# A change to a kernel

A Trainium2 kernel in raw Bass. Each change is traced through the code before it is run; then its result is given, and at the end why.

## The inputs

From the reference program:

~~~python
D_MODEL = 1024
BATCH = 1
SEQ = 1024
DEPTH = 1
ROPE_THETA = 10000.0
NORM_EPS = 1e-6
Q_BLOCK = 128
DIFF_HEADS = 4
DIFF_HEAD_DIM = 64
DIFF_V_DIM = 2 * DIFF_HEAD_DIM
DIFF_WIDTH = DIFF_HEADS * DIFF_V_DIM
DIFF_QK_COLS = DIFF_HEADS * 2 * DIFF_HEAD_DIM
MLA_HEADS = 4
MLA_NOPE = 128
MLA_ROPE = 64
MLA_V = 128
MLA_Q_RANK = 384
MLA_KV_RANK = 256
MLA_WIDTH = MLA_HEADS * MLA_V
SPLIT_SIZES = (DIFF_QK_COLS, DIFF_QK_COLS, DIFF_WIDTH, DIFF_WIDTH,
               MLA_Q_RANK, MLA_KV_RANK, MLA_ROPE, MLA_WIDTH,
               D_MODEL, D_MODEL)
IN_COLS = sum(SPLIT_SIZES)
HEAD_DIM = 64
D_ATTN = D_MODEL // 2
D_RWKV = D_MODEL - D_ATTN
D_MIX = D_ATTN + D_RWKV
N_ATTN_HEADS = D_ATTN // HEAD_DIM
N_RWKV_HEADS = D_RWKV // HEAD_DIM
DILATED_BRANCHES = ((128, 1), (512, 4), (2048, 16))
LORA_DECAY = 32
LORA_AAA = 32
LORA_MV = 32
LORA_GATE = 96
D_FF = 4 * D_MODEL
GN_EPS = 64e-5
N_SHIFT = 3 * D_RWKV + LORA_DECAY + LORA_AAA + LORA_GATE
def setup_inputs(seed=0):
    out = dict(first_inputs(seed))
    for name, value in second_inputs(seed + 1).items():
        if name != "x":
            out[name + "_2"] = value
    return out
def setup_inputs(seed=0):
    import zlib
    import numpy as np
    out = dict(_drawn_inputs(seed))
    spreads = {}
    factors = {'diff_lambda_q1': 5.049,
     'diff_lambda_k1': 3.657,
     'diff_lambda_q2': 8.0,
     'mla_q_norm': 8.0,
     'mla_kv_norm': 8.0,
     'decay_up_2': 5.228,
     'aaa_a0_2': 3.783,
     'gn_w_2': 3.47,
     'gn_b_2': 8.0}
    for name, (base, spread) in spreads.items():
        noise = np.random.default_rng([zlib.crc32(name.encode()), seed]).standard_normal(out[name].shape)
        drawn = base * np.exp(spread * noise) if base else spread * noise
        out[name] = __import__('jax').numpy.asarray(drawn.astype(out[name].dtype))
    for name, factor in factors.items():
        out[name] = (out[name] * factor).astype(out[name].dtype)
    return out
~~~

## The kernel

This version passes the check below. Parts that the changes do not touch are left out, as marked.

~~~python
import concourse.bass as bass
from concourse import mybir
from concourse.alu_op_type import AluOpType as ALU
from contextlib import ExitStack
import math
import numpy as np
F32 = mybir.dt.float32
F32R = mybir.dt.float32r
I32 = mybir.dt.int32
ACT = mybir.ActivationFunctionType
AX = mybir.AxisListType
S = 1024
# ... lines 13 to 34 left out
    def then_inc(self, handle, by):
        return self
class Engine:
    def __init__(self, e):
        self.e, self.seen, self.none = e, {}, Nothing()
    def wait_ge(self, handle, value):
        if self.e is not None and self.seen.get(handle.name, 0) < value:
            self.seen[handle.name] = value
            self.e.wait_ge(handle, value)
    def tt(self, out, a, b, op):
        return self.e.tensor_tensor(out, a, b, op) if self.e else self.none
    def ts(self, out, a, s1, op0, s2=None, op1=None):
        if not self.e:
            return self.none
        return self.e.tensor_scalar(out, a, s1, None, op0) if op1 is None else self.e.tensor_scalar(out, a, s1, s2, op0, op1)
    def stt(self, out, a, s, b, op0, op1):
        return self.e.scalar_tensor_tensor(out, a, s, b, op0, op1) if self.e else self.none
# ... lines 52 to 59 left out
    def recip(self, out, a):
        return self.e.reciprocal(out, a) if self.e else self.none
# ... lines 62 to 65 left out
    def act(self, out, a, f, bias=0.0, scale=1.0, acc=None):
        if not self.e:
            return self.none
        if acc is None:
            return self.e.activation(out, a, f, bias=bias, scale=scale)
        return self.e.activation(out, a, f, bias=bias, scale=scale, accum_out=acc)
    def mm(self, out, l, r, start, stop):
        return self.e.matmul(out, l, r, start=start, stop=stop) if self.e else self.none
    def tr(self, out, a, ident):
        return self.e.transpose(out, a, ident) if self.e else self.none
# ... lines 76 to 79 left out
        self.lanes, self.at, self.mark, self.last = lanes, 0, {}, [None] * len(lanes)
    def restart(self):
        self.at, self.last = 0, [None] * len(self.lanes)
# ... lines 83 to 113 left out
def constants():
    f = np.float32
    c = {}
    c["ident"] = np.eye(128, dtype=f)
    q = np.arange(128)
    caus = np.zeros((128, 1024), f)
    caus[:, 896:] = np.where(q[None, :] <= q[:, None], 0.0, FAR)
    c["caus"] = caus
    u, r, col = (q % 32)[:, None], (q // 32)[:, None], np.arange(448)[None, :]
    dist = np.where(col < 192, 4 * u - 4 * col + 896, 128 + 4 * u + r - (col - 192))
    cnt = ((dist >= 0) & (dist <= 128)).astype(int)
    cnt += (dist >= 0) & (dist % 4 == 0) & (dist <= 512)
    cnt += (dist >= 0) & (dist % 16 == 0)
    c["dil"] = np.where(cnt > 0, -np.log(np.maximum(cnt, 1)), FAR).astype(f)
    t, s_ = (q % 64)[:, None], np.arange(64)[None, :]
    masks = []
    for l in range(6):
# ... lines 131 to 137 stand in the diff
    c["hsel"] = hs
    rs = np.ones((128, 1024), f)
    rs[:, ::64] = 0
    c["reset"] = rs
    inv = (10000.0 ** (-np.arange(0, 64, 2, dtype=np.float64) / 64)).astype(f)
    c["invf"] = np.broadcast_to(inv, (128, 32)).copy()
    return c
def bass_rows(row, n):
    return row.to_broadcast([n, row.shape[1]])
def bc(ap, n):
    return ap.unsqueeze(2).to_broadcast([ap.shape[0], ap.shape[1], n])
# ... lines 149 to 153 left out
        self.plan, self.at, self.upto, self.info, self.done_by = [], {}, {}, {}, {}
# ... lines 155 to 165 left out
        self.at, self.upto, self.loaded, self.extra, self.extra_raw, self.extra_place = {}, {}, 0, {}, {}, []
# ... lines 167 to 254 left out
    at = lambda f, t: f(t) if 0 <= t < 8 else iter(())
    for t in range(12):
        together(at(first, t), at(second, t - 1), at(chain, t - 2), at(norm, t - 3), at(late, t - 4), early(t) if t > 8 else iter(()))
SPLITS = {9: (((0, 1), (1, 1), (2, 1)), ("w0", (3, 1)), ((4, 1), (5, 1)), ((6, 1), "w1"), ((7, 1),), (), ()),
# ... lines 259 to 263 left out
def program(nc, a, out):
    ctx = ExitStack()
    with ctx, nc.allow_non_contiguous_dma(reason="small vectors onto partitions"):
# ... lines 267 to 278 left out
        Bk = [PS[:, 512 * b:512 * b + 512] for b in range(8)]
# ... lines 280 to 284 left out
        load = Loads([signal(f"load{i}", 16) for i in range(6)])
# ... lines 286 to 288 left out
        mm_done, tr_done, sc_done, pv_done = signal("mm_done"), signal("tr_done"), signal("sc_done"), signal("pv_done")
# ... lines 290 to 301 left out
        el_dve, el_act = signal("el_dve"), signal("el_act")
# ... lines 303 to 305 left out
        m_hi, m_lo, added, added_last, relu_out, squared, u_hi, u_lo = (
            signal(n) for n in ("m_hi", "m_lo", "added", "added_last", "relu_out", "squared", "u_hi", "u_lo"))
        top = [0]
        def take(n):
            top[0] += n
            return C[:, top[0] - n:top[0]]
        ident = take(128)
        MASK = take(1024)
# ... lines 314 to 319 stand in the diff
        trig = take(512)
        cosT, sinT = trig[:, 0:256], trig[:, 256:512]
        st = take(512)
        g_q, g_kv, g_sub = take(3), take(2), take(1)
        g_att = take(4)
        posi, posf = take(8), take(8)
        lamv = take(8)
        mu_c, w0_c, a0_c, kk_c, ka_c, rk_c = take(14), take(4), take(4), take(4), take(4), take(4)
# ... lines 328 to 347 left out
        def stat(name, n):
            if name not in columns:
                at = columns.get("at", 0)
                at = 0 if at + n > 512 else at
                columns[name], columns["at"] = at, at + n
            return st[:, columns[name]:columns[name] + n]
# ... lines 354 to 391 left out
        free = [[] for _ in range(8)]
        def wait_all(e, marks):
            for m in marks:
                e.wait_ge(*m)
# ... lines 396 to 420 left out
        def pe_half(pe, key, unit, m, s_, last, waits=()):
# ... lines 422 to 443 left out
        def pe_turn(pe, key, src, n, waits, banks, freed):
            for j0 in range(0, n, 4):
                m = min(4, n - j0)
                b = bank[(*key, j0)] = banks.next()
                wait_all(pe, free[b] + waits + [load["ident"]])
                for j in range(m):
                    i = pe.tr(Bk[b][:, 128 * j:128 * j + 128], src[:, (j0 + j) * 128:(j0 + j + 1) * 128], ident)
                i.then_inc(*tr_done(*key, j0))
# ... lines 452 to 455 left out
        def act_turned(act, key, n, dst3, t, lo=0, scale=1.0):
            for j0 in range(0, n, 4):
                act.wait_ge(*tr_done[(*key, j0)])
                m = min(4, n - j0)
                act.act(dst3[:, lo + j0:lo + j0 + m, t * 128:(t + 1) * 128], turned(key, j0, n), ACT.Copy, scale=scale).then_inc(*tr_act(*key, j0))
        def dve_turned(dve, key, n, dst3, t, gain):
            for j0 in range(0, n, 4):
                dve.wait_ge(*tr_done[(*key, j0)])
# ... lines 464 to 466 left out
        def act_parts(act, key, n, t, lo=0, over=()):
            for j0 in range(0, n, 4):
                m = min(4, n - j0)
                wait_all(act, [tr_done[(*key, j0)]] + list(over))
# ... lines 471 to 478 left out
        def act_mean_sq(act, key, x, waits):
# ... lines 480 to 486 left out
            act.act(ss, ss, ACT.Sqrt).then_inc(*ms_root(*key))
        def dve_mean_sq(dve, key):
            ss = stat(("ms", key), 1)
            dve.wait_ge(*ms_sum[key])
            dve.ts(ss, ss, 1.0 / D, ALU.mult, EPS, ALU.add).then_inc(*ms_mean(*key))
            dve.wait_ge(*ms_root[key])
            dve.recip(ss, ss).then_inc(*ms_inv(*key))
# ... lines 494 to 527 left out
        def pe_attention(pe, name, scores, values, waits, outs=(6, 7), beside=None):
# ... lines 529 to 533 left out
            for s in range(n + 3):
# ... lines 535 to 558 left out
                if 2 <= s < n + 2:
                    q = s - 2
                    for m_ in maps_of(name):
                        pe.wait_ge(*(combined[name, q] if name == "diff" else expd[name, q, m_]))
                        at_col = blocks(name, q)
                        for j0, c in groups(name, q):
# ... lines 565 to 569 left out
                            mk.then_inc(*tr_done(name, "p", q, m_, j0))
# ... lines 571 to 574 left out
        def act_attention(act, name, beside=None, before=None):
            n = units(name)
            for s in range(n + 3):
                if 2 <= s < n + 2:
# ... lines 579 to 581 left out
                    for j0, c in groups(name, q):
                        act.wait_ge(*tr_done[name, "p", q, 0, j0])
# ... lines 584 to 597 left out
        def dve_attention(dve, name, waits, output):
            n = units(name)
            wait_all(dve, waits)
            for s in range(n + (4 if name == "diff" else 3)):
# ... lines 602 to 605 left out
                if s < n:
                    N = keys_of(name, s)
                    mn = stat((name, "mn", s), 2)
                    for m_ in range(2):
                        dve.wait_ge(*sc_done[name, s, m_])
                        old = s - 3
                        if old >= 0:
                            dve.wait_ge(*tr_done[name, "p", old, 0 if name == "diff" else m_, groups(name, old)[-1][0]])
# ... lines 614 to 616 left out
                if 1 <= s < n + 1:
# ... lines 618 to 620 left out
                    dve.recip(r, l).then_inc(*inv_sum(name, q))
                    if name == "diff":
                        N = keys_of(name, q)
                        wait_all(dve, [inv_sum[name, q], lam_dve["sum"]])
                        dve.ts(r[:, 1:2], r[:, 1:2], lamv[:, 5:6], ALU.mult, l[:, 0:1], ALU.mult).then_inc(*combined(name, q, "r"))
                        dve.wait_ge(*combined[name, q, "r"])
                        p0, p1 = slot(name, q, 0)[:, 0:N], slot(name, q, 1)[:, 0:N]
                        dve.stt(p0, p1, r[:, 1:2], p0, ALU.mult, ALU.add).then_inc(*combined(name, q))
                if 2 <= s < n + 2 and name != "diff":
# ... lines 630 to 632 left out
                    for j0, c in groups(name, q):
                        dve.wait_ge(*tr_done[name, "p", q, 1, j0])
# ... lines 635 to 693 left out
        TR = WF[:, 4096:12288]
# ... lines 695 to 702 left out
        SIGW, SIGA, SQ, TS = T2, T3, T4, T4
# ... lines 704 to 706 left out
        E4 = TR[:, 6160:7184]
# ... lines 708 to 733 left out
        halves = [slice(0, 512), slice(512, 1024)]
# ... lines 735 to 742 left out
        def at(*key):
            return bank.get(key, 0)
        def tensor(pe):
# ... lines 746 to 1001 left out
            def down(g):
                ws = [W.take(pe, ("down", g, j)) for j in range(2)]
                for t in range(8):
                    for c in range(2):
# ... lines 1006 to 1008 left out
                        for j, (u, wh, wl) in enumerate(ws):
# ... lines 1010 to 1012 left out
                            pe.mm(Bk[b], uh, wh[:, 0, 512 * c:512 * c + 512], j == 0, False)
                            pe.mm(Bk[b], uh, wl[:, 0, 512 * c:512 * c + 512], False, False)
                            m = pe.mm(Bk[b], ul, wh[:, 0, 512 * c:512 * c + 512], False, j == 1)
# ... lines 1016 to 1031 left out
            for t in range(8):
                for c in range(2):
# ... lines 1034 to 1036 left out
                    for i, (u, wh, wl) in enumerate(ws):
# ... lines 1038 to 1041 left out
                        pe.mm(Bk[b], uh, wh[:, 0, 512 * c:512 * c + 512], i == 0, False)
                        pe.mm(Bk[b], uh, wl[:, 0, 512 * c:512 * c + 512], False, False)
                        m = pe.mm(Bk[b], ul, wh[:, 0, 512 * c:512 * c + 512], False, i == 3)
                    m.then_inc(*mm_done(*key))
                    free[b] = [out_dve[key]]
        def pe_streams(pe):
            turn_v = []
            def stream(key, m):
                u = W.take(pe, key)
                for s_ in range(2):
                    free[pe_half(pe, (*key, s_), u, m, s_, s_ == 1)] = [z_mixed[(*key, s_)]]
                    if turn_v:
                        c = turn_v.pop()
                        pe_turn(pe, ("zv", c), TS, 8, [z_mixed["z", 2, c, 1]], allb, lambda j0: tr_act["zv", c, j0])
                    yield
            def streams(p):
                for x in STREAMS[p]:
                    if x == "g":
                        yield from stream(("z", "g"), 96)
                        continue
                    yield from stream(("z", *x), 128)
                    if x[0] == 2:
                        turn_v.append(x[1])
            def mix_rows():
                b = bank["mix", "ss"] = allb.next()
                wait_all(pe, free[b] + [ms_mean["mixa", "squares"], load["hsel"]])
                for t in range(8):
                    m = pe.mm(Bk[b][:, 2 * t:2 * t + 2], mix_sq[0][:, 128 * t:128 * t + 128], hsel, True, True)
                m.then_inc(*mm_done("mix", "ss"))
                free[b] = [ms_mean["mixa", "sum"]]
                yield
                for s_ in range(2):
                    b = bank["mix", "rows", s_] = allb.next()
                    wait_all(pe, free[b] + [ms_inv["mixa"]])
                    for t in range(4):
                        m = pe.tr(Bk[b][:, 128 * t:128 * t + 128], stat("ssa", 8)[:, 4 * s_ + t:4 * s_ + t + 1].to_broadcast([128, 128]), ident)
                    m.then_inc(*tr_done("mix", "rows", s_))
                    free[b] = [tr_dve["mixa", 3, s_]]
                yield
            def by_token(key, src, waits, emptied):
                b = bank[key] = allb.next()
                wait_all(pe, free[b] + waits + [load["hsel"]])
                for t in range(8):
                    m = pe.mm(Bk[b][:, 2 * t:2 * t + 2], src[:, 128 * t:128 * t + 128], hsel, True, True)
                m.then_inc(*mm_done(*key))
                free[b] = [emptied]
            def elements(p):
                for s_ in range(2):
                    for j, what in enumerate("wa"):
                        b = bank["el", what, p, s_] = allb.next()
                        wait_all(pe, free[b] + [load["decay_up"], load["aaa_up"], lw_done["lw"]])
                    for j, what in enumerate("wa"):
                        r = slice(32 * j, 32 * j + 32)
# ... lines 1095 to 1113 stand in the diff
            for _ in stream(("z", "w"), 128):
                pass
            for p in range(6):
                together(streams(p), mix_rows() if p == 0 else elements(p - 1) if p < 5 else iter(()))
        def pe_chunks(pe):
            cross = ((0, 0), (1, 1), (0, 1), (1, 0))
            lo = lambda k: slice(64 * k, 64 * k + 64)
            def crossed(b, f, o=0):
                for j in range(4):
                    for r, c in cross:
                        m = pe.mm(Bk[b + r][lo(c), lo(4 * o + j)], *f(r, c, j), True, True)
                return m
            def straight(b, f, o=0, past=()):
                for k in range(2):
                    if k:
                        wait_all(pe, past)
                    for j in range(4):
                        for c in range(2):
                            m = pe.mm(Bk[b + (c ^ k)][lo(c), lo(4 * o + j)], *f(c, c ^ k, j), True, True)
# ... lines 1133 to 1140 left out
            def level_x(t, l):
# ... lines 1142 to 1146 left out
                for j in range(4):
                    m = pe.tr(Bk[7][:, 128 * j:128 * j + 128], Tt[z][:, 128 * j:128 * j + 128], ident)
# ... lines 1149 to 1155 left out
            def first(t):
                z = t % 2
                b = 2 * z
                wait_pair(b, [el_dve["rho", 3], el_dve["kht", 3], el_dve["kap", 3], el_dve["bet", 3]])
# ... lines 1160 to 1167 left out
                wait_pair(b, [pr_pool["L", t], load["masks"]])
# ... lines 1169 to 1176 left out
            def rows(t, n):
                src = (KAP, BET, KHT)[n]
                wait_all(pe, free[6])
                for p in range(4):
                    m = pe.tr(Bk[6][:, 128 * p:128 * p + 128], src[:, p, 128 * t:128 * t + 128], ident)
# ... lines 1182 to 1252 left out
            def gate(t, b):
                wait_all(pe, free[b] + [load["gate_up"], xg_done["xg"]])
                pe.mm(Bk[b], XG[0:96, 128 * t:128 * t + 128], UPS[0:96, :], True, True).then_inc(*mm_done("gate_up", t))
# ... lines 1256 to 1308 left out
        def scalar(act):
# ... lines 1310 to 1360 left out
            act.act(ssd, ssd, ACT.Sqrt).then_inc(*od_root("root"))
# ... lines 1362 to 1371 left out
            for t in range(8):
# ... lines 1373 to 1376 left out
                act.act(jsq, Bk[at("cq", t)][:, 0:384], ACT.Square, acc=stat("ssq", 8)[:, t:t + 1]).then_inc(*out_act("cq", t))
            W.hi(act, "ckv")
            act.wait_ge(*w_lo[at("kr", "raw")])
            for t in range(8):
# ... lines 1381 to 1384 left out
                act.act(jsq[:, 0:256], Bk[at("ckv", t)][:, 0:256], ACT.Square, acc=stat("ssk", 8)[:, t:t + 1]).then_inc(*out_act("ckv", t))
# ... lines 1386 to 1388 left out
            for name in ("ssq", "ssk"):
                act.wait_ge(*lr_mean[name])
                act.act(stat(name, 8), stat(name, 8), ACT.Sqrt).then_inc(*lr_root(name))
# ... lines 1392 to 1399 left out
            for h in range(4):
                for s_ in range(2):
                    W.hi(act, ("qn", h, s_))
                    act.wait_ge(*mm_done["qn", h, s_])
                    act.act(qM3[:, h, halves[s_]], Bk[at("qn", h, s_)], ACT.Copy, scale=-MLA_SCALE).then_inc(*out_act("qn", h, s_))
# ... lines 1405 to 1409 left out
            for h in range(4):
                for s_ in range(2):
                    W.hi(act, ("kn", h, s_))
                    act.wait_ge(*mm_done["kn", h, s_])
                    act.act(kM3[:, h, halves[s_]], Bk[at("kn", h, s_)], ACT.Copy).then_inc(*out_act("kn", h, s_))
# ... lines 1415 to 1461 left out
            wait_all(act, [store["x1", t] for t in range(8)] + [tr_done["h2", 7, 4]])
# ... lines 1463 to 1469 left out
            for c in range(4):
                W.hi(act, ("k2", c))
                for s_ in range(2):
                    act.wait_ge(*mm_done["k2", c, s_])
                    act.act(kT2[:, c, halves[s_]], Bk[at("k2", c, s_)], ACT.Copy).then_inc(*out_act("k2", c, s_))
# ... lines 1475 to 1505 left out
            wait_all(act, [store["x2", t] for t in range(4)] + [tr_done["h3", t, 4] for t in range(4)])
# ... lines 1507 to 1547 left out
            for c in range(2):
                act.wait_ge(*out_dve["down", 15, 7, c])
                act.act(junk[:, 512 * c:512 * c + 512], FO[:, 7, 512 * c:512 * c + 512], ACT.Square, acc=stat("ffn7", 2)[:, c:c + 1]).then_inc(
                    *ms_sum("ffn", 7, c))
            wait_all(act, [ms_sum["ffn", 7, 1], ms_mean["ffn", 7]])
            ss = stat("ffn7", 2)
            act.act(ss[:, 1:2], ss[:, 1:2], ACT.Sqrt, bias=ss[:, 0:1], scale=1.0 / D).then_inc(*ms_root("ffn", 7))
# ... lines 1555 to 1558 left out
        def act_streams(act):
            count = [0]
            old = {}
            def stream(key, cols, mu):
                W.hi(act, key)
                n = count[0]
                count[0] += 1
                zf = Zf[n % 2]
                for s_ in range(2):
                    W.hi(act, (*key, s_))
                    wait_all(act, [mm_done[(*key, s_)], load["mu"], load["mu_w"], load["mu_g"], zero_dve["pad", n % 2]] + old.get(n - 2, []))
                    act.act(zf[0:cols, 8 + 512 * s_:520 + 512 * s_], Bk[at(*key, s_)][0:cols, :], ACT.Copy, scale=mu).then_inc(*z_out(*key, s_))
                    if turn_v:
                        turned_v(turn_v.pop())
                    yield
                old[n] = [z_mixed[(*key, 1)]]
            turn_v = []
            def turned_v(c):
                for h in range(2):
                    wait_all(act, [tr_done["zv", c, 4 * h]] + ([store["v", c - 1, h]] if c else [mm_done["el", "a", 3, 1]]))
                    act.act(v_ring[h].rearrange("p (t d) -> p t d", t=4), turned(("zv", c), 4 * h, 8), ACT.Copy).then_inc(*tr_act("zv", c, 4 * h))
            def streams(p):
                for x in STREAMS[p]:
                    if x == "g":
                        yield from stream(("z", "g"), 96, mu_c[0:96, 13:14])
                        continue
                    yield from stream(("z", *x), 128, mu_c[:, 4 * x[0] + x[1]:4 * x[0] + x[1] + 1])
                    if x[0] == 2:
                        turn_v.append(x[1])
            def mix_rows():
                ssa = stat("ssa", 8)
                act.wait_ge(*ms_mean["mixa"])
                act.act(ssa, ssa, ACT.Sqrt).then_inc(*ms_root("mixa"))
                yield
            def elements(p):
# ... lines 1594 to 1602 stand in the diff
                    for s_ in range(2):
                        act.wait_ge(*mm_done["el", what, p, s_])
                        act.act(dst[:, halves[s_]], Bk[at("el", what, p, s_)], ACT.Sigmoid, bias=col[:, p:p + 1]).then_inc(*el_act(what, p, s_))
# ... lines 1606 to 1612 stand in the diff
                yield
            for _ in stream(("z", "w"), 64, mu_c[0:64, 12:13]):
                pass
            wait_all(act, [z_mixed["z", "w", 0], z_mixed["z", "w", 1]])
            act.act(LW[0:32, :], LW[0:32, :], ACT.Tanh).then_inc(*lw_done("lw"))
            for p in range(6):
                together(*([streams(p), mix_rows()] if p == 0 else [elements(p - 1), streams(p)] if p < 5 else [streams(p)]))
            wait_all(act, [z_mixed["z", "g", 1], mm_done["el", "a", 3, 1]])
            act.act(XG[0:96, :], TS[0:96, :], ACT.Sigmoid).then_inc(*xg_done("xg"))
        def act_chunks(act):
# ... lines 1623 to 1667 left out
            def chain(t):
                z = t % 2
                yield from (None,) * 6
# ... lines 1671 to 1673 left out
            def norm(t):
                yield from (None,) * 3
                s2 = stat(("gn2", t), 8)
                act.wait_ge(*gn_dve["var", t])
                act.act(s2, s2, ACT.Sqrt).then_inc(*gn_act("root", t))
                yield from (None,) * 4
            def late(t):
                if t < 7:
                    yield from (None,) * 5
# ... lines 1683 to 1709 left out
        def vector(dve):
            def scale_h(t):
                ss = dve_mean_sq(dve, ("h", t))
                wait_all(dve, [table["norm_in"]] + ([tr_done["h", t - 2, 4]] if t > 1 else []))
                dve.stt(x_scaled[t % 2], xr[:, t, :], ss, n_in_row, ALU.mult, ALU.mult).then_inc(*scaled("h", t))
# ... lines 1715 to 1729 left out
            dve.tt(A3, bc(posf, 32), invf.unsqueeze(1).to_broadcast([128, 8, 32]), ALU.mult).then_inc(*table(1))
            MAGIC = 12582912.0
            dve.wait_ge(*table[1])
            dve.ts(tmpB, tmpA, 1.0 / TWO_PI, ALU.mult, MAGIC, ALU.add).then_inc(*table(2))
            dve.wait_ge(*table[2])
            dve.ts(tmpB, tmpB, MAGIC, ALU.subtract).then_inc(*table(3))
            c1 = 6.28125
            c2 = float(np.float32(np.floor((TWO_PI - c1) * 2 ** 21) / 2 ** 21))
            for i, c_ in enumerate((c1, c2, TWO_PI - c1 - c2)):
                dve.wait_ge(*table[3 + i])
                dve.stt(tmpA, tmpB, -c_, tmpA, ALU.mult, ALU.add).then_inc(*table(4 + i))
            PI = 3.1415925
            dve.wait_ge(*table[6])
            dve.ts(tmpB, tmpA, math.pi / 2, ALU.add).then_inc(*table(7))
            dve.wait_ge(*table[7])
            dve.ts(cosT, tmpB, PI, ALU.is_gt).then_inc(*table(8))
            dve.wait_ge(*table[8])
            dve.stt(tmpB, cosT, -TWO_PI, tmpB, ALU.mult, ALU.add).then_inc(*table(9))
            dve.wait_ge(*table[9])
            dve.ts(tmpB, tmpB, PI, ALU.min, -PI, ALU.max).then_inc(*table(10))
            dve.ts(tmpA, tmpA, PI, ALU.min, -PI, ALU.max).then_inc(*table("end"))
# ... lines 1751 to 1775 left out
            dve.tt(lamv[:, 4:5], lamv[:, 3:4], lamv[:, 2:3], ALU.subtract).then_inc(*lam_dve("less"))
            dve.wait_ge(*lam_dve["less"])
            dve.ts(lamv[:, 5:6], lamv[:, 4:5], -LAMBDA_INIT, ALU.add).then_inc(*lam_dve("sum"))
# ... lines 1779 to 1786 left out
            def out_diff(q, i, h, b, r):
                dve.ts(R0[:, h * 1024 + i * 128:h * 1024 + (i + 1) * 128], b[:, 0:128], r[:, 0:1], ALU.mult).then_inc(*att_out("diff", q))
# ... lines 1789 to 1796 left out
            dve.ts(ssd, ssd, 1.0 / 128, ALU.mult, EPS, ALU.add).then_inc(*od_scale("mean"))
            dve.wait_ge(*od_root["root"])
            dve.recip(ssd, ssd).then_inc(*od_scale("inv"))
            dve.wait_ge(*od_scale["inv"])
            dve.ts(ssd, ssd, 1.0 - LAMBDA_INIT, ALU.mult).then_inc(*od_scale("scale"))
# ... lines 1802 to 1819 left out
            for name, n in (("ssq", 384), ("ssk", 256)):
                ss = stat(name, 8)
                dve.wait_ge(*out_act["ckv", 7])
                dve.ts(ss, ss, 1.0 / n, ALU.mult, EPS, ALU.add).then_inc(*lr_mean(name))
                dve.wait_ge(*lr_root[name])
                dve.recip(ss, ss).then_inc(*lr_inv(name))
            dve.wait_ge(*lr_inv["ssk"])
            for t in range(8):
                dve.ts(cqr[:, t, :], cqr[:, t, :], stat("ssq", 8)[:, t:t + 1], ALU.mult).then_inc(*lr_scaled("lq", t))
            wait_all(dve, [load["mla_q_norm"], load["mla_kv_norm"], tr_done["kr", 7, 0]])
# ... lines 1830 to 1867 left out
            def final_line():
                nonlocal fa
                for i, t in line((0, 1, 3), fa):
                    if i == 0:
                        ss = dve_mean_sq(dve, ("final", t))
                        dve.wait_ge(*load["norm_final"])
                        dve.stt(X1[:, t, :], X1[:, t, :], ss, MASK, ALU.mult, ALU.mult).then_inc(*scaled("final", t))
                    elif i == 1:
                        ss = dve_mean_sq(dve, ("h2", t))
                        wait_all(dve, [load["norm_mix_pre"]] + ([tr_done["h2", t - 3, 4]] if t > 2 else []))
                        dve.stt(h2buf[t % 3], X1[:, t, :], ss, g2row, ALU.mult, ALU.mult).then_inc(*scaled("h2", t))
# ... lines 1879 to 1912 left out
            def mix_line():
                nonlocal xa
                for i, t in line((0, 1, 3), xa):
                    if i == 0:
                        ss = dve_mean_sq(dve, ("mix", t))
                        dve.wait_ge(*load["norm_mix_post"])
                        dve.stt(MX[t], MX[t], ss, MASK, ALU.mult, ALU.mult).then_inc(*scaled("mix", t))
                    elif i == 1:
                        ss = dve_mean_sq(dve, ("h3", t))
                        dve.wait_ge(*load["norm_ffn_pre"])
                        dve.stt(MX[t], X2[t], ss, grow, ALU.mult, ALU.mult).then_inc(*scaled("h3", t))
# ... lines 1924 to 1931 left out
            wait_all(dve, [store["x2", t] for t in range(4)] + [tr_done["h3", t, 4] for t in range(4)])
# ... lines 1933 to 1948 left out
            def down(g):
                for j in range(2):
                    W.lo(dve, ("down", g, j))
                for t in range(8):
                    for c in range(2):
# ... lines 1954 to 1956 left out
                        if g == 0:
                            wait_all(dve, [store["x2", k] for k in range(8)] + [tr_done["h3", k, 4] for k in range(8)])
# ... lines 1959 to 1963 left out
            def finish(t):
# ... lines 1965 to 1967 left out
                dve.stt(Y, Y, ss, MASK, ALU.mult, ALU.mult).then_inc(*scaled("ffn", t))
# ... lines 1969 to 1978 left out
            ss = stat("ffn7", 2)
            for t in range(8):
                for c in range(2):
# ... lines 1982 to 1986 left out
                    if t == 7:
                        scaled_half(c)
                        if not c:
                            dve.wait_ge(*ms_sum["ffn", 7, 0])
                            dve.ts(ss[:, 0:1], ss[:, 0:1], 1.0 / D, ALU.mult, EPS, ALU.add).then_inc(*ms_mean("ffn", 7))
            dve.wait_ge(*ms_root["ffn", 7])
            dve.recip(ss[:, 1:2], ss[:, 1:2]).then_inc(*ms_inv("ffn", 7))
            wait_all(dve, [ms_inv["ffn", 7], load["x2", 7]])
            for c in range(2):
                dve.wait_ge(*scaled["ffn", 7, c])
                x = X3[7][:, 512 * c:512 * c + 512]
                dve.stt(x, relu_buf[c], ss[:, 1:2], x, ALU.mult, ALU.add).then_inc(*added_last("ffn", c))
        def dve_streams(dve):
# ... lines 2000 to 2002 left out
            dve.ts(mu_less[:, 0:12], mu_c[:, 0:12], -1.0, ALU.mult, 1.0, ALU.add)
            dve.ts(mu_less[0:64, 12:13], mu_c[0:64, 12:13], -1.0, ALU.mult, 1.0, ALU.add)
            dve.ts(mu_less[0:96, 13:14], mu_c[0:96, 13:14], -1.0, ALU.mult, 1.0, ALU.add)
            dve.ts(ka_less, ka_c, -1.0, ALU.mult, 1.0, ALU.add).then_inc(*zero_dve("less"))
            dve.wait_ge(*zero_dve["less"])
# ... lines 2008 to 2013 left out
            def stream(key, cols, less, dst, waits=()):
                W.lo(dve, key)
                n = count[0]
                count[0] += 1
                for s_ in range(2):
                    W.lo(dve, (*key, s_))
                    wait_all(dve, [z_out[(*key, s_)]] + list(waits))
                    dve.stt(dst[:, halves[s_]], Bk[at(*key, s_)][0:cols, :], less, Zf[n % 2][0:cols, 7 + 512 * s_:519 + 512 * s_],
                            ALU.mult, ALU.add).then_inc(*z_mixed(*key, s_))
                    yield
            def streams(p):
                for x in STREAMS[p]:
                    if x == "g":
                        yield from stream(("z", "g"), 96, mu_less[0:96, 13:14], TS[0:96, :], [tr_done["zv", 3, 4]])
                        continue
                    j, c = x
                    less = mu_less[:, 4 * j + c:4 * j + c + 1]
# ... lines 2031 to 2037 stand in the diff
                dve.red(ssa, Bk[at("mix", "ss")][:, 0:16].rearrange("p (t h) -> p t h", t=8), ALU.add).then_inc(*ms_mean("mixa", "sum"))
                dve.wait_ge(*ms_mean["mixa", "sum"])
                dve.ts(ssa, ssa, 1.0 / 512, ALU.mult, EPS, ALU.add).then_inc(*ms_mean("mixa"))
                dve.wait_ge(*ms_root["mixa"])
                dve.recip(ssa, ssa).then_inc(*ms_inv("mixa"))
                yield
                for s_ in range(2):
                    wait_all(dve, [tr_done["mix", "rows", s_], load["g_att"]])
                    for p in range(4):
                        x = mixA[:, p, halves[s_]]
                        dve.stt(x, x, g_att[:, p:p + 1], Bk[at("mix", "rows", s_)], ALU.mult, ALU.mult).then_inc(*tr_dve("mixa", p, s_))
# ... lines 2049 to 2060 stand in the diff
                dve.tt(b_, h_, b_, ALU.mult).then_inc(*el_dve("kht1", p))
# ... lines 2062 to 2071 stand in the diff
                yield
                wait_all(dve, [el_act["e2", p], el_dve["kap0", p, 1]])
                dve.tt(h_, b_, T1, ALU.mult).then_inc(*el_dve("kht", p))
                dve.wait_ge(*el_dve["kht", p])
                dve.tt(b_, k_, SIGA, ALU.mult).then_inc(*el_dve("b1", p))
                dve.wait_ge(*el_dve["b1", p])
                chunk = lambda x: x.rearrange("p (c n) -> p c n", n=64)
                dve.tt(chunk(k_)[:, :, 1:64], chunk(k_)[:, :, 1:64], chunk(E4)[:, :, 0:63], ALU.mult).then_inc(*el_dve("kap", p))
                dve.tt(b_, b_, T1, ALU.mult).then_inc(*el_dve("bet", p))
                dve.wait_ge(*mm_done["el", "b", p])
                dve.copy(bon3[:, :, 2 * p:2 * p + 2], Bk[at("el", "b", p)][:, 0:16].rearrange("p (t h) -> p t h", t=8)).then_inc(*el_dve("bon", p))
                yield
            for _ in stream(("z", "w"), 64, mu_less[0:64, 12:13], LW[0:64, :]):
# ... lines 2085 to 2087 left out
        def dve_chunks(dve):
# ... lines 2089 to 2095 left out
            def first(t):
                z = t % 2
                wait_all(dve, [load["masks"], pr_pe["lx", t]])
# ... lines 2099 to 2127 left out
            def chain(t):
                z = t % 2
                if t == 0:
                    wait_all(dve, [xg_done["xg"], el_dve["wc", 3]])
# ... lines 2132 to 2155 left out
            def norm(t):
# ... lines 2157 to 2161 left out
                dve.red(s1, y3, ALU.add).then_inc(*gn_dve("sum", t))
                dve.wait_ge(*gn_dve["sum", t])
                dve.ts(s1, s1, 1.0 / 64, ALU.mult).then_inc(*gn_dve("mean", t))
                dve.wait_ge(*gn_dve["mean", t])
                dve.tt(y3, y3, bc(s1, 64), ALU.subtract).then_inc(*gn_dve("less", t))
# ... lines 2167 to 2170 left out
                dve.wait_ge(*(gn_last if t == 7 else gn_pool)["sq", t])
                dve.red(s2, y2, ALU.add).then_inc(*gn_dve("sum2", t))
                dve.wait_ge(*gn_dve["sum2", t])
                dve.ts(s2, s2, 1.0 / 64, ALU.mult, GN_EPS, ALU.add).then_inc(*gn_dve("var", t))
                yield
                dve.wait_ge(*gn_act["root", t])
                dve.recip(s2, s2).then_inc(*gn_dve("inv", t))
                dve.wait_ge(*gn_dve["inv", t])
# ... lines 2179 to 2190 left out
            def gated_out(t, b):
                wait_all(dve, [(gn_last if t == 7 else gn_pool)["all", t], mm_done["gate_up", t]] + ([tr_done["mr", t - 1, 0]] if t else []))
# ... lines 2193 to 2214 left out
        def norm_fast(e, t, part):
            fast = gn_last if t == 7 else gn_pool
            y = YB[t % 2]
            if part == 0:
                wait_all(e, [gn_dve["less", t]] + ([gn_pool["all", t - 1]] if t else []))
                e.tt(Y2, y, y, ALU.mult).then_inc(*fast("sq", t))
# ... lines 2221 to 2228 left out
        def gpsimd(po):
# ... lines 2230 to 2252 left out
            for t in range(8):
                po.ts(ckr[:, t, :], ckr[:, t, :], stat("ssk", 8)[:, t:t + 1], ALU.mult).then_inc(*lr_pool("lk", t))
# ... lines 2255 to 2305 left out
        def po_streams(po):
            po.wait_ge(*tr_dve["mixa", 3, 1])
            store.go(po, "mix", md, R1)
            for c in range(4):
                for h in range(2):
                    po.wait_ge(*tr_act["zv", c, 4 * h])
                    store.go(po, ("v", c, h), vd3[:, 4 * h:4 * h + 4, 128 * c:128 * c + 128], v_ring[h].rearrange("p (t d) -> p t d", t=4))
        def po_chunks(po):
            def first(t):
                heads8 = L_[t % 2].rearrange("p (h s) -> p h s", h=8)
                wait_all(po, [pr_dve["l", t], load["masks"]])
                po.tt(heads8, heads8, ident64.unsqueeze(1).to_broadcast([128, 8, 64]), ALU.add).then_inc(*pr_pool("L", t))
                yield from (None,) * 7
            def idle(t):
                yield from (None,) * 7
            def norm(t):
# ... lines 2322 to 2324 left out
                yield from (None,) * 3
# ... lines 2326 to 2333 left out
        def sync(sp):
# ... lines 2335 to 2339 left out
            get("ident", ident, a["c_ident"])
# ... lines 2341 to 2357 left out
            wait_all(sp, [tr_done["o", 0, 7, 0]])
            get("wkv", wkv3, a["w_ukv"][0].rearrange("(k p) n -> p k n", p=128))
            W.load_until(sp, ("g", 1, 0, 7))
            wait_all(sp, [tr_done["lq", 7, 0]])
# ... lines 2362 to 2392 left out
            wait_all(sp, [tr_done["m", 1, 7, 0]])
            get("norm_mix_pre", g2row, row("norm_mix_pre_2"))
            W.load_until(sp, ("out", 1, 7))
            def vec_cols(name, c0, n):
                return a[name].rearrange("l n -> (l n)")[c0:c0 + n].rearrange("(k p) -> p k", p=128 if n >= 128 else n)
            for key, dst, name, c0, n in (
                    ("g_att", g_att, "attn_out_gain_2", 0, 512),
                    ("mu", mu_c[:, 0:12], "mu_shift_2", 0, 1536), ("mu_w", mu_c[0:64, 12:13], "mu_shift_2", 1536, 64),
                    ("mu_g", mu_c[0:96, 13:14], "mu_shift_2", 1600, 96), ("w0", w0_c, "decay_w0_2", 0, 512), ("a0", a0_c, "aaa_a0_2", 0, 512),
# ... lines 2402 to 2408 stand in the diff
            get("dil", MASK[:, 576:1024], a["c_dil"])
            W.load_until(sp, ("dil", 1))
            wait_all(sp, [mm_done["k2", 3, 1]] + [store["v2", t] for t in range(6)])
            for f in range(2):
                get(("vp", f), VP[f], rowd[512 * f:512 * f + 4 * VP[f].shape[0], :].rearrange("(w r) d -> w r d", r=4))
            W.load_until(sp, ("dil", 31))
            wait_all(sp, [row_max["dil", 31, 1]])
# ... lines 2416 to 2419 left out
            wait_all(sp, [el_dve["sum", 3], mm_done["el", "a", 3, 1]])
# ... lines 2421 to 2432 left out
            get("norm_ffn_pre", grow, row("norm_ffn_pre_2"))
# ... lines 2434 to 2463 left out
def kernel(**inputs):
    import concourse.bacc as bacc
    from concourse.bass_utils import run_bass_kernel_spmd
    nc = bacc.Bacc("TRN2", target_bir_lowering=False, num_devices=1)
    arrays = {n: np.ascontiguousarray(v) for n, v in inputs.items() if np.asarray(v).size}
# ... lines 2469 to 2475 left out
~~~

## The check

Each version is built for the chip and then run in the instruction-level simulator with its race detector on. The run must end, and the outputs must be finite and agree with the reference within bounds. A version can fail by a data race, a semaphore race, a deadlock, NaN or inf, wrong values, a read of memory that it has not written, or a refusal by the build. The simulator fills memory that was never written with NaN and refuses most reads of bytes that still belong to an earlier tile.

## Change 1, to the kernel above

~~~diff
--- before.py
+++ after.py
@@ -131,7 +131,8 @@
         m = 1 << l
         masks.append((t // (2 * m) == s_ // (2 * m)) & ((s_ // m) % 2 == 1) & ((t // m) % 2 == 0) | (t == s_))
     masks += [s_ > t, s_ >= t, t == s_]
-    c["masks"] = np.concatenate([x.astype(f) for x in masks] + [-(t > s_).astype(f), -(s_ >= t).astype(f)], 1)
+    c["masks"] = np.concatenate([x.astype(f) for x in masks] + [-(t > s_).astype(f), -(s_ >= t).astype(f)] +
+                                [np.repeat((q // 64 == h)[:, None], 64, 1).astype(f) for h in range(2)], 1)
     hs = np.zeros((128, 2), f)
     hs[:64, 0] = 1
     hs[64:, 1] = 1
@@ -314,6 +315,7 @@
         grow = take(1024)
         cut64 = lambda k: grow[:, 64 * k:64 * k + 64]
         lvl = [cut64(l) for l in range(6)]
+        by_pair = grow[:, 704:832]
         supt, incl, ident64, minus_slow, minus_incl = (cut64(k) for k in range(6, 11))
         hsel = take(2)
         invf = take(32)
@@ -1095,19 +1097,13 @@
                         b = bank["el", what, p, s_]
                         pe.mm(Bk[b], UP[r, 128 * p:128 * p + 128], LW[r, halves[s_]], True, True).then_inc(*mm_done("el", what, p, s_))
                         free[b] = [el_act[what, p, s_]]
-                by_token(("el", "s", p), SQ, [el_act["sq", p]], el_dve["max", p])
-                yield
-                yield
-                inv = stat(("kn", p), 16)
                 for s_ in range(2):
                     b = bank["el", "n", p, s_] = allb.next()
-                    wait_all(pe, free[b] + [el_dve["inv", p]])
-                    for t in range(4):
-                        for h in range(2):
-                            c = 8 * s_ + 2 * t + h
-                            m = pe.mm(Bk[b][64 * h:64 * h + 64, 128 * t:128 * t + 128], inv[:, c:c + 1].to_broadcast([128, 64]), ident, True, True)
-                    m.then_inc(*mm_done("el", "n", p, s_))
-                    free[b] = [el_dve["kap0", p, s_]]
+                    wait_all(pe, free[b] + [el_act["sq", p], load["masks"]])
+                    pe.mm(Bk[b], by_pair, SQ[:, halves[s_]], True, True).then_inc(*mm_done("el", "n", p, s_))
+                    free[b] = [el_dve["max", p, s_]]
+                yield
+                yield
                 yield
                 by_token(("el", "b", p), SIGW, [el_dve["b0", p]], el_dve["bon", p])
                 yield
@@ -1594,9 +1590,9 @@
                 act.wait_ge(*z_mixed["z", 1, p, 1])
                 act.act(SQ, KHT[:, p, :], ACT.Square, scale=kk_c[:, p:p + 1]).then_inc(*el_act("sq", p))
                 yield
-                inv = stat(("kn", p), 16)
-                act.wait_ge(*el_dve["max", p])
-                act.act(inv, inv, ACT.Sqrt).then_inc(*el_act("root", p))
+                for s_ in range(2):
+                    act.wait_ge(*el_dve["max", p, s_])
+                    act.act(E4[:, halves[s_]], E4[:, halves[s_]], ACT.Sqrt).then_inc(*el_act("root", p, s_))
                 if p:
                     wait_all(act, [mm_done["el", "b", p - 1], el_dve["b1", p - 1]])
                 for what, dst, col in (("w", SIGW, w0_c), ("a", SIGA, a0_c)):
@@ -1606,7 +1602,7 @@
                 wait_all(act, [el_act["a", p, 1], store["mix"]])
                 act.act(BET[:, p, :], SIGA, ACT.Identity, bias=ka_less[:, p:p + 1], scale=ka_c[:, p:p + 1]).then_inc(*el_act("ka", p))
                 yield
-                wait_all(act, [el_dve["sum", p]] + ([el_dve["kap", p - 1]] if p else []))
+                wait_all(act, [el_dve["sum", p], el_dve["kap0", p, 1]])
                 act.act(E4, T1, ACT.Exp, scale=-math.exp(-0.5)).then_inc(*el_act("e4", p))
                 act.wait_ge(*el_act["e4", p])
                 act.act(T1, T1, ACT.Exp, scale=math.exp(-0.5)).then_inc(*el_act("e2", p))
@@ -2031,7 +2027,7 @@
                     if j < 2:
                         yield from stream(("z", *x), 128, less, (RHO, KHT)[j][:, c, :])
                     else:
-                        yield from stream(("z", *x), 128, less, TS, [tr_done["zv", c - 1, 4]] if c else [mm_done["el", "s", 3]])
+                        yield from stream(("z", *x), 128, less, TS, [tr_done["zv", c - 1, 4]] if c else [mm_done["el", "n", 3, 1]])
             def mix_rows():
                 ssa = stat("ssa", 8)
                 dve.wait_ge(*mm_done["mix", "ss"])
@@ -2049,12 +2045,18 @@
                 yield
             def elements(p):
                 r_, k_, b_, h_ = RHO[:, p, :], KAP[:, p, :], BET[:, p, :], KHT[:, p, :]
-                inv = stat(("kn", p), 16)
-                wait_all(dve, [mm_done["el", "s", p]] + [load[n] for n in ("k_k", "r_k", "w0", "a0")])
-                dve.ts(inv, Bk[at("el", "s", p)][:, 0:16], 1e-24, ALU.max).then_inc(*el_dve("max", p))
-                yield
-                dve.wait_ge(*el_act["root", p])
-                dve.recip(inv, inv).then_inc(*el_dve("inv", p))
+                wait_all(dve, [load[n] for n in ("k_k", "r_k", "w0", "a0")] + ([el_dve["kap", p - 1], el_dve["wc", p - 1]] if p else []))
+                for s_ in range(2):
+                    dve.wait_ge(*mm_done["el", "n", p, s_])
+                    dve.ts(E4[:, halves[s_]], Bk[at("el", "n", p, s_)], 1e-24, ALU.max).then_inc(*el_dve("max", p, s_))
+                yield
+                for s_ in range(2):
+                    dve.wait_ge(*el_act["root", p, s_])
+                    dve.recip(E4[:, halves[s_]], E4[:, halves[s_]]).then_inc(*el_dve("inv", p, s_))
+                for s_ in range(2):
+                    dve.wait_ge(*el_dve["inv", p, s_])
+                    dve.stt(k_[:, halves[s_]], h_[:, halves[s_]], kk_c[:, p:p + 1], E4[:, halves[s_]], ALU.mult, ALU.mult).then_inc(
+                        *el_dve("kap0", p, s_))
                 wait_all(dve, [el_act["w", p, 1], load["reset"]] + ([el_act["e2", p - 1], el_dve["bet", p - 1]] if p else []))
                 dve.scan(T1, MASK, SIGW, 0.0, ALU.mult, ALU.add).then_inc(*el_dve("sum", p))
                 dve.wait_ge(*el_act["ka", p])
@@ -2062,10 +2064,6 @@
                 wait_all(dve, [el_dve["kht1", p], el_dve["sum", p]])
                 dve.stt(SIGW, r_, rk_c[:, p:p + 1], b_, ALU.mult, ALU.mult).then_inc(*el_dve("b0", p))
                 yield
-                for s_ in range(2):
-                    dve.wait_ge(*mm_done["el", "n", p, s_])
-                    dve.stt(k_[:, halves[s_]], h_[:, halves[s_]], kk_c[:, p:p + 1], Bk[at("el", "n", p, s_)], ALU.mult, ALU.mult).then_inc(
-                        *el_dve("kap0", p, s_))
                 wait_all(dve, [el_act["e4", p], el_dve["b0", p]])
                 dve.tt(r_, r_, E4, ALU.mult).then_inc(*el_dve("rho", p))
                 dve.copy(WC3[:, p, :], E4.rearrange("p (c n) -> p n c", n=64)[:, 63, :]).then_inc(*el_dve("wc", p))
@@ -2402,7 +2400,7 @@
                     ("k_k", kk_c, "k_k_2", 0, 512), ("k_a", ka_c, "k_a_2", 0, 512)):
                 get(key, dst, vec_cols(name, c0, n))
             get("r_k", rk_c, a["r_k_2"].rearrange("l (k h) c -> (h c) (l k)", h=2))
-            get("masks", grow[:, 0:704], a["c_masks"])
+            get("masks", grow[:, 0:832], a["c_masks"])
             get("hsel", hsel, a["c_hsel"])
             W.load_until(sp, ("v2", 7))
             wait_all(sp, [scaled["final", 7]])
~~~

### Trace

1. Hunks in order.
- `c["masks"]`: two more 64-column blocks.
- `by_pair = grow[:, 704:832]`: a new view.
- PE `elements`: `by_token(("el", "s", p))` and the 8-per-half transposing matmuls go. Two matmuls of `by_pair` with `SQ` come in, keys `("el","n",p,s_)`, freed by `el_dve["max",p,s_]`.
- ACT: `Sqrt` on halves of `E4`; `e4` now waits on `kap0`, no longer on `kap` of p-1.
- DVE stream: the `TS` wait changes key.
- DVE `elements`: max and reciprocal in `E4`, `kap0` moved up one step, four `stat(("kn",p),16)` gone.
- SP: the masks load is 832 wide.

2. Widths. Six levels, three masks and two negated masks give 11*64 = 704 columns. Two more blocks give 832. `np.repeat((q // 64 == h)[:, None], 64, 1)` is [128,64], so source and destination of `get("masks", ...)` are both [128,832]. `grow` has 1024 columns, so the view is in bounds. `supt` to `minus_incl` use cuts 6 to 10, ending at 704. Whether another view lives in `grow[:, 704:]` lies in left-out lines.

3. Does the matmul compute the old quantity? It gives `by_pair.T @ SQ`: output row m sums the partitions k with k//64 == m//64. Each partition of a 64-row head thus receives that head's sum of squares for token n. The old path took max, root and reciprocal per token and head, then spread the result over the same 64 rows. The new one spreads first. `SQ` is still Square(kk*h), and `kap0` is still h*kk*inverse norm. Values agree up to rounding.

4. Legality. The stationary operand is 128 columns and the moving one 512. The output is 512 fp32, 2 KiB, exactly one bank, with start and stop both True. `dve.ts` reads one PSUM tensor and writes SBUF in fp32. The new `stt` reads `h_` and `E4`, both SBUF at partition 0, so no quadrant mismatch arises.

5. Is `by_pair` written before its first read? PE waits on `load["masks"]`, and that load fills all 832 columns. It is issued before `hsel`, which round 0's `mix_rows` already needs, so the new wait adds no later load to the chain. The next printed tenant of `grow`, `norm_ffn_pre`, is loaded after SP waits on `el_dve["sum", 3]`. DVE issues that after `max` for p = 3, so the `by_pair` reads are over.

6. `E4` for p = 0. DVE waits on `mm_done["el","n",0,s_]`, then writes max. ACT waits on `max` per half and writes the root. DVE waits on `root`, writes the reciprocal, waits on `inv`, then reads in `kap0`. Every read after write has a semaphore, the DVE-to-DVE one included; the Trainium skill's Vector page says the pipeline drain alone does not make that safe.

7. `E4` between trips, p = 1. The last readers for p = 0 are `rho`, the `WC3` copy and `kap`. Before the first max, DVE waits on `el_dve["kap",0]` and `el_dve["wc",0]`. `rho` increments the same counter earlier on the in-order queue, so it is covered as well. Trips 2 and 3 repeat this.

8. ACT drops its `el_dve["kap", p-1]` wait before `e4`. Does that expose old readers? It now waits on `el_dve["kap0", p, 1]`, a higher value of the same counter, coming after the max that waited for `kap`. That value also covers this trip's `inv` write and `kap0` reads in both halves. `e4` cannot overwrite either.

9. `SQ` reuse. ACT writes `SQ` for p = 1 after having waited on both `max` marks of p = 0, and each follows its matmul. The last trip: stream (2,0) writes `TS`, the same buffer, after `mm_done["el","n",3,1]`. The s_ = 0 matmul precedes it on PE, and matmuls complete in program order, so both reads have finished.

10. PSUM banks. PE's first step takes four banks for w/a and two for n, six against five before. Were the ring `allb` eight wide, none repeats inside the step. The n banks are freed by max in DVE's first step. The w/a banks are freed by ACT sigmoids after root, which needs only max. Could this be a cycle? PE needs sq, DVE needs PE's n, ACT's root needs DVE's max, and DVE's second step needs root. ACT's `e4` in its third step needs `kap0` from DVE's second. No edge points back.

11. Yields. PE had s, two yields, n, yield, b; now it has n, three yields, b. ACT and DVE keep their counts, so interleaving with `streams` is unchanged. DVE still waits on an `el` matmul issued in PE's same step, so the order against the weight splits in `W.lo` keeps its shape.

12. The moved `kap0` writes `KAP[:, p, :]` earlier. Which waits did it have before? It came after `el_act["w",p,1]`, `load["reset"]`, `el_act["ka",p]` and `el_dve["b0",p]`; `ka` follows `store["mix"]`. The early write no longer has `store["mix"]` behind it. If `KAP` shared bytes with `R1`, the mix store could still be reading them. The printed lines put that store wait directly before the first `BET` write, pointing to `BET` as the tenant of `R1`. `KAP` is another buffer of four 1024-column rows. The region map is left out, so this stays open but unsupported.

13. Later users of `k_`: `b1` and `kap` come after DVE's wait on `kap0`, and `h_` is overwritten only after that same wait. The scan into `T1` keeps its waits on `e2` and `bet` of p-1. `LW`, `UP` and the sigmoid targets are untouched.

14. `E4` is first written earlier too: step one of `elements(0)` rather than ACT's step three. Older PE readers of those bytes are done, since `mm_done["el","n",0,0]` lies past `mix_rows`. Other older tenants of `TR[:, 6160:7184]` are not printed.

15. The `stat` ring. Removing 4*16 = 64 columns shifts whatever is allocated afterwards, and `at` wraps at 512. A wrapped name could land on a live one. Lifetimes are short against 512 columns, but the allocation order is in left-out lines, so a residual risk stays.

16. Weighing. Arithmetic, operand rules, `E4` hand-offs, `SQ` reuse and the wait graph all hold. The riskiest new access is max and root written into `E4`, closed by the DVE wait on `kap`/`wc` of p-1 and the ACT wait on `el_dve["kap0", p, 1]`. The moved `KAP` write against the mix store and the shifted statistics columns are possible races without a printed line behind them. The forecast is that the version passes.

Verdict before the run: it passes the check (chance of passing: 81 in 100).

### Result

The version passed the check. It also gave the right result on a Trainium2 chip.

## Why change 1 passed

A near version deadlocked:

~~~text
DeadlockException: Deadlock detected!
simulate(): machine quiescent with 11 timeline(s) still parked — deadlock:
  Core 0: ACT waits for DVE, DVE waits for ACT.
  Core 0: ACT is stuck at I-2995 (Activation, kernel.py:70): el_dve (Sem170) is 7 and must be >= 9. DVE I-21156 (TensorScalarPtr, kernel.py:51) would add 1, but comes 1 instruction after I-21155, where DVE is stuck; 56 more instructions would add to it.
  Core 0: DVE is stuck at I-21155 (TensorScalarPtr, kernel.py:51): z_out (Sem166) is 8 and must be >= 9. ACT I-2999 (Activation, kernel.py:70) would add 1, but comes 2 instructions after I-2995, where ACT is stuck; 19 more instructions would add to it.
[cut]
~~~

From that version to this one:

~~~diff
--- before.py
+++ after.py
@@ -2054,4 +2054,8 @@
                     dve.wait_ge(*el_act["root", p, s_])
                     dve.recip(E4[:, halves[s_]], E4[:, halves[s_]]).then_inc(*el_dve("inv", p, s_))
+                for s_ in range(2):
+                    dve.wait_ge(*el_dve["inv", p, s_])
+                    dve.stt(k_[:, halves[s_]], h_[:, halves[s_]], kk_c[:, p:p + 1], E4[:, halves[s_]], ALU.mult, ALU.mult).then_inc(
+                        *el_dve("kap0", p, s_))
                 wait_all(dve, [el_act["w", p, 1], load["reset"]] + ([el_act["e2", p - 1], el_dve["bet", p - 1]] if p else []))
                 dve.scan(T1, MASK, SIGW, 0.0, ALU.mult, ALU.add).then_inc(*el_dve("sum", p))
@@ -2061,8 +2065,4 @@
                 dve.stt(SIGW, r_, rk_c[:, p:p + 1], b_, ALU.mult, ALU.mult).then_inc(*el_dve("b0", p))
                 yield
-                for s_ in range(2):
-                    dve.wait_ge(*el_dve["inv", p, s_])
-                    dve.stt(k_[:, halves[s_]], h_[:, halves[s_]], kk_c[:, p:p + 1], E4[:, halves[s_]], ALU.mult, ALU.mult).then_inc(
-                        *el_dve("kap0", p, s_))
                 wait_all(dve, [el_act["e4", p], el_dve["b0", p]])
                 dve.tt(r_, r_, E4, ALU.mult).then_inc(*el_dve("rho", p))
~~~

The riskiest hand-off is ACT's `e4` wait, `[el_dve["sum", p], el_dve["kap0", p, 1]]`, because both engines interleave element steps with streams.

In the near version `kap0` stood after DVE's second `yield`. For p = 0, `el_dve` counts two `max`, two `inv`, then `sum`, `kht1` and `b0`, giving 7. The two `kap0` make 9. The message shows 7 with 9 needed, so ACT was at `e4` for p = 0. DVE I-21156, likely the first `kap0`, stood one instruction behind I-21155, which waited for `z_out` 9. The increment to 9 came two ACT instructions after I-2995: `e2` follows `e4`, then likely the stream's copy. Each engine held what the other needed.

In this version the `kap0` loop precedes `dve.scan(...)` in the same step as the reciprocal. The count becomes `max` 2, `inv` 4, `kap0` 6, `sum` 7. The old `sum` wait therefore already covers `kap0`, and `Engine.wait_ge` skips a value that it has already passed. The new wait adds no edge to DVE's next step, while still ordering `e4` after the reads of `E4` by `kap0`. The rule comes from the code, and the message confirms it: a wait must not name an increment queued behind a stream that needs the waiter's own later work.

The trace in hindsight. The forecast was right. Step 10 decided the question of a cycle: "ACT's `e4` in its third step needs `kap0` from DVE's second" is the right relation. Its graph left out `z_out`, the edge that closed the near version's cycle. Step 11 touches the streams only by counting yields, so the main reason is partial.

Step 12 is false in saying that the old `kap0` "came after" the wait `el_dve["b0",p]`. That wait stood after the `kap0` loop. Only the instruction issuing `b0` preceded it, with waits on `kht1` and `sum`.

Steps 2, 12, 14 and 15 rested partly on left-out lines. The passing check found no fault in the earlier `KAP` and `E4` writes or the shifted statistics columns on the run made. The separate chip run gave the right result.

To carry over. When a wait is retargeted to an instruction in interleaved engine programs, count the semaphore values and check whether that instruction sits behind a stream wait that needs the waiter's own later output.
